# A change to a kernel

A Trainium2 kernel in Tile for eight cores. Each change is traced through the code before it is run; then its result is given, and at the end why.

## The inputs

From the reference program:

~~~python
D_MODEL = 1024
BATCH = 1
SEQ = 2048
DEPTH = 1
D_A = D_MODEL
D_B = D_MODEL
D_MIX = D_A + D_B
N_GROUPS_A = 8
N_HEADS_B = 8
HEAD_DIM_B = D_B // N_HEADS_B
CHUNK = 128
SHORT_CONV = 3
FILTER_EMB = 33
FILTER_HIDDEN = 64
DECAY_TARGET = 1e-2
FAST_DECAY_PCT = 0.3
SLOW_DECAY_PCT = 1.5
D_IN = 4 * D_A + 3 * D_B
EPS = 1e-6
kernel_name = "hyena_gmlp_parallel_hybrid_block"
_drawn_inputs = setup_float32
def setup_float32(seed: int = 0) -> dict:
    key = jax.random.key(0)
    ks = jax.random.split(key, 24)
    n = jax.random.normal
    f32 = jnp.float32
    return {
        "x": n(ks[0], (BATCH, SEQ, D_MODEL), f32),
        "pre_norm_w": 1.0 + 0.05 * n(ks[1], (D_MODEL,), f32),
        "w_in": n(ks[2], (D_MODEL, D_IN), f32) * D_MODEL ** -0.5,
        "conv_w": n(ks[3], (SHORT_CONV, 3 * D_A), f32) * SHORT_CONV ** -0.5,
        "conv_b": 0.01 * n(ks[4], (3 * D_A,), f32),
        "filt_w1": n(ks[5], (FILTER_EMB, FILTER_HIDDEN), f32) * FILTER_EMB ** -0.5,
        "filt_b1": 0.1 * n(ks[6], (FILTER_HIDDEN,), f32),
        "filt_freq1": 1.0 + 0.05 * n(ks[7], (FILTER_HIDDEN,), f32),
        "filt_w2": n(ks[8], (FILTER_HIDDEN, FILTER_HIDDEN), f32) * FILTER_HIDDEN ** -0.5,
        "filt_b2": 0.1 * n(ks[9], (FILTER_HIDDEN,), f32),
        "filt_freq2": 1.0 + 0.05 * n(ks[10], (FILTER_HIDDEN,), f32),
        "filt_w3": n(ks[11], (FILTER_HIDDEN, FILTER_HIDDEN), f32) * FILTER_HIDDEN ** -0.5,
        "filt_b3": 0.1 * n(ks[12], (FILTER_HIDDEN,), f32),
        "filt_freq3": 1.0 + 0.05 * n(ks[13], (FILTER_HIDDEN,), f32),
        "filt_w_out": n(ks[14], (FILTER_HIDDEN, 2 * D_A), f32) * FILTER_HIDDEN ** -0.5,
        "hyena_skip": 0.1 * n(ks[15], (D_A,), f32),
        "sgu_norm_w": 1.0 + 0.05 * n(ks[16], (D_B,), f32),
        "sgu_norm_b": 0.01 * n(ks[17], (D_B,), f32),
        "sgu_w": n(ks[18], (N_HEADS_B, CHUNK, CHUNK), f32) * CHUNK ** -0.5,
        "sgu_b": 1.0 + 0.05 * n(ks[19], (N_HEADS_B, CHUNK), f32),
        "w_out": n(ks[20], (D_MIX, D_MODEL), f32) * D_MIX ** -0.5,
        "post_norm_w": 1.0 + 0.05 * n(ks[21], (D_MODEL,), f32),
    }
def setup_float32(seed=0):
    import zlib
    import numpy as np
    out = dict(_drawn_inputs(seed))
    spreads = {}
    factors = {'conv_b': 59.329,
     'filt_w1': 2.876,
     'filt_b1': 8.0,
     'filt_freq1': 8.0,
     'filt_w2': 2.987,
     'filt_b2': 8.0,
     'filt_freq2': 8.0,
     'filt_w3': 2.784,
     'filt_b3': 8.0,
     'filt_freq3': 34.555,
     'sgu_norm_b': 8.0}
    for name, (base, spread) in spreads.items():
        noise = np.random.default_rng([zlib.crc32(name.encode()), seed]).standard_normal(out[name].shape)
        drawn = base * np.exp(spread * noise) if base else spread * noise
        out[name] = __import__('jax').numpy.asarray(drawn.astype(out[name].dtype))
    for name, factor in factors.items():
        out[name] = (out[name] * factor).astype(out[name].dtype)
    return out
def setup_inputs():
    return {k: jnp.asarray(v).astype(jnp.bfloat16) for k, v in setup_float32(0).items()}
~~~

## The kernel

This version passes the check below.

~~~python
import math
import ml_dtypes
import numpy as np
from concourse import bass, mybir
from concourse.libnrt import PhysicalAddress, get_dma_mask_from_physical, logical_to_physical_core_id
F32 = mybir.dt.float32
BF = mybir.dt.bfloat16
AF = mybir.ActivationFunctionType
ALU = mybir.AluOpType
ADD, SUB, MUL = ALU.add, ALU.subtract, ALU.mult
L, D = 2048, 1024
EPS = 1e-6
CORES = ("core_a", "core_b", "hbm")
GROUP = [list(range(8))]
MAGIC = 1.5 * 2.0**23
TWO_PI_DOWN = 6.283185
def input_shard_spec():
    return {
        "x": (None, CORES, None),
        "hyena_skip": (CORES,),
        "sgu_norm_w": (CORES,),
        "sgu_norm_b": (CORES,),
        "sgu_w": (CORES, None, None),
        "sgu_b": (CORES, None),
    }
def _tables():
    n = 4096
    k1 = np.arange(256)
    p = np.arange(128)
    ft = np.zeros((128, 8, 2, 512), np.float64)
    gt = np.zeros((128, 8, 4, 256), np.float64)
    n1 = np.arange(256)
    for n2 in range(8):
        for kt in range(2):
            th = 2 * np.pi * np.outer(8 * (kt * 128 + p) + n2, k1 + 0.5) / n
            ft[:, n2, kt, :256] = np.cos(th)
            ft[:, n2, kt, 256:] = -np.sin(th)
            th = 2 * np.pi * np.outer(kt * 128 + p + 0.5, 8 * n1 + n2) / n
            gt[:, n2, kt] = (2 / n) * np.cos(th)
            gt[:, n2, 2 + kt] = -(2 / n) * np.sin(th)
    f32 = np.float32
    bands = 16
    t = np.linspace(0.0, 1.0, L, dtype=f32)[:, None]
    w = (f32(2.0 * math.pi) * np.arange(L, dtype=f32)[:, None] / f32(L)).astype(f32)
    f = np.linspace(1e-4, bands - 1, bands, dtype=f32)[None, :]
    fw = (f * w).astype(f32)
    z = np.concatenate([t, np.cos(fw), -np.sin(fw)], axis=-1).astype(f32)
    z2 = np.zeros((97, 1024), f32)
    z2[0:33] = z[:1024].T
    z2[64:97] = z[1024:].T
    deltas = np.abs(np.linspace(math.log(1e-2) / 1.5, math.log(1e-2) / 0.3, D, dtype=f32)).astype(f32)
    t1 = (np.arange(L) / (L - 1)).astype(f32)
    def split(v):
        parts = []
        for _ in range(3):
            parts.append(v.astype(ml_dtypes.bfloat16).astype(f32))
            v = v - parts[-1]
        return parts
    tp, dp = split(t1[8 * p]), split(-deltas)
    decl = np.stack([tp[0], tp[0], tp[1], tp[0], tp[1], tp[2]] + [np.ones(128, f32)] * 3)
    decr = np.zeros((9, 16, D), f32)
    for i in range(16):
        cp = split(-deltas * t1[1024 * (i // 8) + i % 8])
        decr[:, i] = np.stack([dp[0], dp[1], dp[0], dp[2], dp[1], dp[0]] + cp)
    return (
        ft.astype(ml_dtypes.bfloat16),
        gt.astype(ml_dtypes.bfloat16),
        z2,
        decl.astype(ml_dtypes.bfloat16),
        decr.astype(ml_dtypes.bfloat16),
        np.eye(128, dtype=f32),
    )
def kernel(tc, ins, outs):
    nc = tc.nc
    V, S, P, T = nc.vector, nc.scalar, nc.gpsimd, nc.tensor
    out = outs[0]
    ft_np, gt_np, z2_np, decl_np, decr_np, cst_np = _tables()
    ft_d = nc.inline_tensor(ft_np, name="ftab")
    gt_d = nc.inline_tensor(gt_np, name="gtab")
    z2_d = nc.inline_tensor(z2_np, name="ztab")
    decl_d = nc.inline_tensor(decl_np, name="dltab")
    decr_d = nc.inline_tensor(decr_np, name="drtab")
    cst_d = nc.inline_tensor(cst_np, name="ctab")
    ET = mybir.EngineType
    SYNC = mybir.DependencyInfo(mybir.DependencyClass.Sync, mybir.DependencyReason.DATA)
    with tc.sbuf_pool(name="sb", bufs=1) as sb, tc.psum_pool(name="psp", bufs=8) as psp:
        def tl(name, shape, dt=BF, tag=None):
            return sb.tile(shape, dt, name=name, tag=tag or name)
        def ps(shape=(128, 512), dt=F32):
            return psp.tile(list(shape), dt, name="ps", tag="ps")
        with tc.manual_schedule(engines={ET.PE, ET.DVE, ET.Activation, ET.SP, ET.Pool}):
            xs = tl("xs", [128, 2, 1024])
            xv = ins["x"][0].rearrange("(q a) f -> q a f", a=2)
            for a in range(2):
                nc.sync.dma_start(out=xs[:, a], in_=xv[:, a])
            cst = tl("cst", [128, 128], F32)
            nc.scalar.dma_start(out=cst[:], in_=cst_d[:])
            z2 = tl("z2", [97, 128], F32)
            rows = tl("rows", [8, 128])
            rowsb = tl("rowsb", [6, 128])
            wsm = tl("wsm", [64, 3, 64])
            def vec2(E, i, nm):
                E.dma_start(
                    out=rowsb[i : i + 1].rearrange("p (h c) -> p h c", h=2),
                    in_=ins[nm][:].unsqueeze(0).unsqueeze(0).broadcast_to([1, 2, 64]),
                )
            nc.sync.dma_start(out=rows[:], in_=ins["pre_norm_w"][:].rearrange("(a c) -> a c", a=8))
            pid = nc.sync.partition_id()
            ch = bass.ds(pid * 128, 128)
            w_view = ins["w_in"].rearrange("(kt p) n -> p kt n", p=128)
            G_X0, G_X1, G_V, G_GATE, G_U, G_SV, G_SG = range(7)
            wg = {}
            def load_w(g, slot=None):
                wg[g] = tl(f"wg{g}", [128, 8, 128], tag=f"wgs{g if slot is None else slot}")
                return nc.sync.dma_start(out=wg[g][:], in_=w_view[:, :, bass.ds(pid * 128 + g * 1024, 128)])
            load_w(G_V)
            load_w(G_X1)
            for i, nm in enumerate(["filt_b1", "filt_freq1", "filt_b2", "filt_freq2", "filt_b3", "filt_freq3"]):
                vec2(P, i, nm)
            P.dma_start(out=wsm[0:33, 0], in_=ins["filt_w1"][:, :])
            for i in (1, 2):
                P.dma_start(out=wsm[:, i], in_=ins[f"filt_w{i + 1}"][:, :])
            nc.sync.dma_start(out=z2[:], in_=z2_d[:, ch])
            rowsc = tl("rowsc", [14, 128])
            nc.sync.dma_start(out=rowsc[0:9, :], in_=ins["conv_w"].rearrange("k (g c) -> (k g) c", g=3)[:, ch])
            nc.sync.dma_start(out=rowsc[9:12, :], in_=ins["conv_b"][:].rearrange("(g c) -> g c", g=3)[:, ch])
            nc.sync.dma_start(out=rowsc[12:13, :], in_=ins["hyena_skip"][:].unsqueeze(0))
            nc.sync.dma_start(out=rowsc[13:14, :], in_=ins["sgu_norm_w"][:].unsqueeze(0))
            dl = tl("dl", [9, 128])
            dr = tl("dr", [9, 16, 128], BF, "kx")
            nc.sync.dma_start(out=dl[:], in_=decl_d[:])
            nc.sync.dma_start(out=dr[:], in_=decr_d[:, :, ch])
            wo = tl("wo", [64, 2, 128])
            nc.sync.dma_start(out=wo[:], in_=ins["filt_w_out"].rearrange("j (d c) -> j d c", d=2)[:, :, ch])
            warm = tl("warm", [128, 512], BF, "f1")
            V.memset(warm[:], 0.0)
            epsc = tl("epsc", [128, 1], F32)
            V.memset(epsc[:], EPS)
            dummy = tl("dummy", [128, 1], F32)
            S.activation(out=dummy[:], in_=epsc[:], func=AF.Sqrt)
            wf = tl("wf", [128, 3, 128], F32)
            V.memset(wf[:], 0.0)
            pwarm = ps()
            def warmup(n):
                for _ in range(n):
                    T.matmul(pwarm[:], lhsT=warm[:, 0:128], rhs=warm[:], start=True, stop=True)
            warmup(8)
            mhalf = tl("mhalf", [128, 16], F32)
            P.memset(mhalf[:], -0.5)
            ones_c = tl("ones_c", [128, 1])
            P.memset(ones_c[:], 1.0)
            ones_r = tl("ones_r", [1, 128])
            P.memset(ones_r[:], 1.0)
            cA = [tl(f"cA{c}", [128, 2, 8, 129], tag=("cA2", "cA1")[c]) for c in range(2)]
            cB = [tl(f"cB{c}", [128, 2, 8, 128], tag=("cB2", "cB1")[c]) for c in range(2)]
            cC = [tl(f"cC{c}", [128, 2, 8]) for c in range(2)]
            ident = tl("ident", [128, 128])
            V.tensor_copy(ident[:], cst[:])
            junk = tl("junk", [128, 1024], tag="junk")
            ss = tl("ss", [128, 2, 2], F32)
            xn = tl("xn", [128, 2, 1024], tag="us")
            for a in range(2):
                S.activation(out=junk[:, 0:512], in_=xs[:, a, 0:512], func=AF.Square, accum_out=ss[:, 0, a : a + 1])
                xh = xs[:, a, 512:1024]
                V.scalar_tensor_tensor(xn[:, a, 512:1024], xh, 1.0, xh, MUL, MUL, accum_out=ss[:, 1, a : a + 1])
            V.tensor_tensor(ss[:, 0], ss[:, 0], ss[:, 1], ADD)
            rstd = tl("rstd", [128, 2], F32)
            S.activation(out=rstd[:], in_=ss[:, 0], func=AF.Sqrt, scale=1.0 / D, bias=epsc[:])
            pc = ps((128, 8), BF)
            T.transpose(pc[:], rows[:], ident[0:8, 0:8])
            warmup(4)
            prew = tl("prew", [128, 8], F32)
            frs = tl("frs", [128, 3], F32)
            bfr = tl("bfr", [128, 3], F32)
            S.activation(out=dummy[:], in_=epsc[:], func=AF.Exp)
            V.reciprocal(rstd[:], rstd[:])
            for a in range(2):
                V.tensor_scalar(xn[:, a], xs[:, a], rstd[:, a : a + 1], None, MUL)
            V.tensor_copy(prew[:], pc[:])
            hl = tl("hl", [128, 128])
            hs = [z2, tl("h0", [128, 128], F32), tl("h1", [128, 128], F32), hl]
            mar, mam = tl("mar", [128, 128], F32), tl("mam", [128, 128], F32)
            def mlp(i, mid=None):
                kk = 97 if i == 0 else 128
                p = ps((128, 128))
                T.matmul(p[:], lhsT=wf[0:kk, i], rhs=hs[i][0:kk], start=True, stop=True)
                S.activation(out=mar[:], in_=p[:], func=AF.Identity, scale=frs[:, i : i + 1], bias=bfr[:, i : i + 1])
                V.tensor_scalar(mam[:], mar[:], MAGIC, None, ADD)
                V.scalar_tensor_tensor(mar[:], mam[:], MAGIC, mar[:], SUB, SUB)
                if mid is not None:
                    mid()
                return S.activation(out=hs[i + 1][:], in_=mar[:], func=AF.Sin, scale=-TWO_PI_DOWN)
            mine = tl("mine", [128, 2, 8, 128])
            pts = [ps((128, 2, 256), BF) for q in range(4)]
            def xt(kt, a):
                T.transpose(
                    pts[kt // 2][:, kt % 2, a * 128 : a * 128 + 128], xn[:, a, kt * 128 : kt * 128 + 128], ident[:]
                )
            for kt in range(8):
                xt(kt, 0)
            for kt in range(8):
                xt(kt, 1)
            for c in range(2):
                for kt in range(8):
                    o = mine[:, c, kt].rearrange("p (q a) -> p a q", a=2)
                    i_ = pts[kt // 2][:, kt % 2].rearrange("p (a c q) -> p c a q", a=2, c=2)[:, c]
                    if kt // 2 % 2 == 0:
                        V.tensor_scalar(o, i_, prew[:, kt : kt + 1], None, MUL)
                    else:
                        S.activation(out=o, in_=i_, func=AF.Copy, scale=prew[:, kt : kt + 1])
            xg = tl("xg", [128, 16384], tag="xgall")
            xv = [
                xg[:, 0:8192].rearrange("p (k R f) -> p k R f", k=4, R=8),
                xg[:, 8192:].rearrange("p (k R f) -> p k R f", k=2, R=8),
            ]
            def tok(t, j):
                return t.rearrange("p (R c i) -> p c R i", R=8, c=2)[:, j // 2, j % 2 * 4 : j % 2 * 4 + 4]
            def rk(p):
                return p.rearrange("p (R i) -> p R i", R=4)
            def sub(t):
                return t.rearrange("p (s i) -> p s i", i=128)
            def xcols(c, kt, rs):
                n = 2 if c == 0 else 4
                return xv[c][:, kt // n, rs, kt % n * 128 : kt % n * 128 + 128]
            def proj(g, j, p, kts=range(8)):
                for kt in kts:
                    T.matmul(
                        p[:], lhsT=wg[g][:, kt], rhs=xcols(j // 2, kt, slice(j % 2 * 4, j % 2 * 4 + 4)), start=(kt == 0),
                        stop=(kt == 7),
                    )
            GI = {G_V: 0, G_X1: 1}
            def blk(t, g, j):
                return t[j // 2][:, GI[g], j % 2 * 4 : j % 2 * 4 + 4]
            def conv_piece(g, j):
                p = ps()
                proj(g, j, p)
                conv_evac(g, j, p)
            def conv_evac(g, j, p):
                pv = rk(p[:])
                A, B, C = (blk(t, g, j) for t in (cA, cB, cC))
                S.activation(out=B, in_=pv, func=AF.Identity, scale=colb[:, 3 + g : 4 + g], bias=colb[:, 9 + g : 10 + g])
                S.activation(out=A[:, :, 1:129], in_=pv, func=AF.Copy, scale=colb[:, g : g + 1])
                S.activation(out=C, in_=pv[:, :, 0], func=AF.Copy, scale=colb[:, 6 + g : 7 + g])
                b = B[:, :, 0:127]
                V.scalar_tensor_tensor(b, pv[:, :, 1:128], colb[:, 6 + g : 7 + g], b, MUL, ADD)
            def conv_edge():
                def add(o, x, y):
                    V.tensor_tensor(o, x, y, ADD)
                (A0_, A1_), (B0_, B1_), (C0_, C1_) = cA, cB, cC
                add(B0_[:, :, :, 127], B0_[:, :, :, 127], C1_[:])
                add(B1_[:, :, 0:7, 127], B1_[:, :, 0:7, 127], C0_[:, :, 1:8])
                add(A1_[:, :, :, 0], A0_[:, :, :, 128], B1_[:, :, :, 0])
                add(A0_[:, :, 1:8, 0], A1_[:, :, 0:7, 128], B0_[:, :, 1:8, 0])
                V.tensor_copy(A0_[:, :, 0, 0], B0_[:, :, 0, 0])
                for A, B in zip(cA, cB):
                    add(A[:, :, :, 127], A[:, :, :, 127], B[:, :, :, 127])
                uc = u[:].rearrange("p (R c i) -> p c R i", R=8, c=2)
                for c in range(2):
                    V.tensor_tensor(
                        uc[:, c, :, 0:128:127], cA[c][:, 0, :, 0:128:127], cA[c][:, 1, :, 0:128:127], MUL
                    )
            u = tl("u", [128, 2048])
            def conv_in(E, g, j):
                a = blk(cA, g, j)[:, :, 1:127]
                E.tensor_tensor(a, a, blk(cB, g, j)[:, :, 1:127], ADD)
            def piece_sums(j):
                for g in (G_V, G_X1):
                    conv_in(V if j == 3 and g == G_X1 else P, g, j)
                (V if j == 3 else P).tensor_tensor(
                    tok(u[:], j)[:, :, 1:127], blk(cA, G_V, j)[:, :, 1:127], blk(cA, G_X1, j)[:, :, 1:127], MUL
                )
            sd = tl("sd", [128, 2, 8, 2, 128])
            def taps(kt, n2):
                ph = ps((128, 2, 2, 128))
                for j in range(2):
                    T.matmul(
                        ph[:, j].rearrange("p d c -> p (d c)"),
                        lhsT=h3[64 * kt : 64 * kt + 64, n2 + j :: 8],
                        rhs=wsd[64 * kt : 64 * kt + 64].rearrange("p d c -> p (d c)"),
                        start=True, stop=True,
                    )
                V.tensor_tensor(
                    sd[:, kt, n2 : n2 + 2], ph[:],
                    dec[:, kt * 8 + n2 : kt * 8 + n2 + 2].unsqueeze(2).broadcast_to([128, 2, 2, 128]), MUL,
                )
            h3g = tl("h3", [128, 8, 128], tag="junk2")
            h3 = h3g[:].rearrange("p r i -> p (r i)")
            outs_x = [xv[0][:, k] for k in range(4)] + [xv[1][:, k] for k in range(2)]
            srcs_x = [mine[:, 0, 2 * k : 2 * k + 2].rearrange("p k i -> p (k i)") for k in range(4)]
            srcs_x += [mine[:, 1, 4 * k : 4 * k + 4].rearrange("p k i -> p (k i)") for k in range(2)]
            with tc.collective(replica_groups=GROUP, shared_outs=outs_x + [h3g[:]], sems=7) as cc:
                for i, (o, i_) in enumerate(zip(outs_x, srcs_x)):
                    cc.remote_dma_broadcast_einops(o, i_, remote_sem=cc.sems[i], repeat="R p f -> S p R f")
                for hh in range(2):
                    V.tensor_copy(wf[64 * hh : 64 * hh + 33, 0, 64 * hh : 64 * hh + 64], wsm[0:33, 0])
                pcb = ps((128, 6), BF)
                T.transpose(pcb[:], rowsb[:], ident[0:6, 0:6])
                warmup(3)
                dec = tl("dec", [128, 16, 128])
                pds = []
                for q in range(4):
                    pd = ps()
                    T.matmul(
                        pd[:], lhsT=dl[:], rhs=dr[:, 4 * q : 4 * q + 4].rearrange("p a b -> p (a b)"), start=True, stop=True
                    )
                    pds.append(pd)
                pcc = ps((128, 14), BF)
                T.transpose(pcc[:], rowsc[:], ident[0:14, 0:14])
                for q in range(4):
                    S.activation(out=dec[:, 4 * q : 4 * q + 4].rearrange("p a b -> p (a b)"), in_=pds[q][:], func=AF.Exp)
                colb = tl("colb", [128, 14], F32)
                cols = tl("cols", [128, 6], F32)
                V.tensor_copy(cols[:], pcb[:])
                V.tensor_scalar(frs[:], cols[:, 1:6:2], 1.0 / (2.0 * math.pi), None, MUL)
                V.tensor_tensor(bfr[:], cols[:, 0:6:2], frs[:], MUL)
                V.tensor_copy(colb[:], pcc[:])
                mlp(0)
                for hh in range(2):
                    V.tensor_copy(wf[64 * hh : 64 * hh + 64, 1:3, 64 * hh : 64 * hh + 64], wsm[:, 1:3])
                for i, o in enumerate(outs_x):
                    cc.wait_inc(cc.sems[i], 16, acquire=[o])
                p0 = {(g, j): ps() for g in (G_V, G_X1) for j in range(2)}
                def part(g, k):
                    for j in range(2):
                        proj(g, j, p0[(g, j)], (2 * k, 2 * k + 1))
                part(G_V, 0)
                part(G_X1, 0)
                part(G_V, 1)
                mlp(1)
                part(G_X1, 1)
                part(G_V, 2)
                sin3 = mlp(2)
                part(G_V, 3)
                part(G_X1, 2)
                part(G_X1, 3)
                cc.remote_dma_broadcast_einops(h3g[:], hl[:], remote_sem=cc.sems[6], repeat="R p f -> S p R f")
                cc.wait_inc(cc.sems[6], 16, acquire=[h3g[:]])
            for g in (G_V, G_X1):
                for j in range(2):
                    conv_evac(g, j, p0[(g, j)])
            for j in range(2):
                piece_sums(j)
            ft = tl("ft", [128, 8, 2, 512])
            for q in range(4):
                d = nc.sync.dma_start(out=ft[:, 2 * q : 2 * q + 2], in_=ft_d[:, 2 * q : 2 * q + 2])
                if q == 0:
                    tc.add_manual_dep(d.ins, sin3.ins.name, SYNC, reason="bulk loads follow the gather")
            for g in (G_SV, G_SG, G_U):
                load_w(g)
            sgw = tl("sgw", [128, 128])
            nc.sync.dma_start(out=sgw[:], in_=ins["sgu_w"][0])
            nbb = tl("nbb", [128, 128])
            nc.sync.dma_start(out=nbb[:], in_=ins["sgu_norm_b"][:].unsqueeze(0).broadcast_to([128, 128]))
            sgb = tl("sgb", [1, 128])
            nc.sync.dma_start(out=sgb[:], in_=ins["sgu_b"][:, :])
            wv = ins["w_out"].rearrange("(a p) n -> p a n", p=128)
            KV = tl("KV", [128, 2, 2, 8, 2, 128])
            def filt_dft(n2, ms=range(4)):
                for m in ms:
                    pk = ps((128, 2, 2, 128))
                    for j in range(2):
                        one = n2 + j in (0, 4)
                        d = slice(m // 2, m // 2 + 1) if one else slice(0, 2)
                        for kt in range(2):
                            T.matmul(
                                pk[:, j, d].rearrange("p d c -> p (d c)"),
                                lhsT=ft[:, n2 + j, kt, m * 128 : m * 128 + 128],
                                rhs=sd[:, kt, n2 + j, d].rearrange("p d c -> p (d c)"),
                                start=(kt == 0), stop=(kt == 1),
                            )
                    if n2 in (0, 4):
                        S.copy(KV[:, m // 2, m % 2, n2, m // 2], pk[:, 0, m // 2])
                        S.copy(KV[:, m // 2, m % 2, n2 + 1], pk[:, 1])
                    else:
                        S.copy(KV[:, m // 2, m % 2, n2 : n2 + 2], pk[:])
            R2 = math.sqrt(0.5)
            NP = 24
            STRIPS = ((V, 0, 128 - NP), (P, 128 - NP, 128))
            bft = {}
            for nm, n, tag in (
                ("a", 4, "f1"), ("b", 4, "f2"), ("cx", 4, "bcx"), ("bx", 4, "bbx"), ("cd", 2, "cd"), ("dd", 2, "dd"),
                ("pq", 2, "pq"), ("fg", 2, "fg"), ("fh", 2, "cd"),
            ):
                bft[nm] = (n, tag)
            def dft8(E, lo, hi, A, B, x_t, key, swap=False):
                r, i = (1, 0) if swap else (0, 1)
                w = hi - lo
                pool_s = "" if E is V else "p"
                def tt(o, p, q, op):
                    E.tensor_tensor(o, p, q, op)
                def ten(nm):
                    n, tag = bft[nm]
                    return sb.tile([128, 2, 2, n, w], BF, name=f"{key}{nm}{pool_s}", tag=f"{tag}{pool_s}")
                def at(t, ri, l, n=1):
                    return t[:, ri, :, l : l + n]
                def ab(t, l, n=1):
                    return t[:, :, :, l : l + n].rearrange("p a b n w -> p (a b) n w")
                def xa(ri, l, n=1):
                    return x_t[:, ri, :, l : l + n, lo:hi]
                def xab(l, n=1):
                    return x_t[:, :, :, l : l + n, lo:hi].rearrange("p a b n w -> p (a b) n w")
                aa, bb = ten("a"), ten("b")
                for o, op in ((aa, ADD), (bb, SUB)):
                    for ri in range(2):
                        tt(at(o, ri, 0, 4), A(ri, 0, 4), A(ri, 4, 4), op)
                if B is None:
                    ax, bx = aa, bb
                else:
                    ax, bx = ten("cx"), ten("bx")
                    for ri in range(2):
                        tt(at(ax, ri, 1), B(ri, 1, 1), B(ri, 5, 1), ADD)
                        tt(at(ax, ri, 3), B(ri, 3, 1), B(ri, 7, 1), ADD)
                        tt(at(bx, ri, 1, 3), B(ri, 1, 3), B(ri, 5, 3), SUB)
                cd, dd, pq = ten("cd"), ten("dd"), ten("pq")
                tt(ab(cd, 0, 2), ab(aa, 0, 2), ab(aa, 2, 2), ADD)
                tt(xab(0), ab(cd, 0), ab(cd, 1), ADD)
                tt(xab(4), ab(cd, 0), ab(cd, 1), SUB)
                tt(ab(dd, 0), ab(aa, 0), ab(aa, 2), SUB)
                tt(ab(dd, 1), ab(ax, 1), ab(ax, 3), SUB)
                tt(ab(pq, 0), ab(bb, 1), ab(bb, 3), SUB)
                tt(ab(pq, 1), ab(bx, 1), ab(bx, 3), ADD)
                E.tensor_scalar(
                    pq[:].rearrange("p a b c d -> p (a b c d)"), pq[:].rearrange("p a b c d -> p (a b c d)"), R2, None, MUL
                )
                tt(xa(r, 2), at(dd, r, 0), at(dd, i, 1), ADD)
                tt(xa(i, 2), at(dd, i, 0), at(dd, r, 1), SUB)
                tt(xa(r, 6), at(dd, r, 0), at(dd, i, 1), SUB)
                tt(xa(i, 6), at(dd, i, 0), at(dd, r, 1), ADD)
                fg, fh = ten("fg"), ten("fh")
                tt(at(fg, r, 0), at(bb, r, 0), at(bx, i, 2), ADD)
                tt(at(fg, i, 0), at(bb, i, 0), at(bx, r, 2), SUB)
                tt(at(fg, r, 1), at(bb, r, 0), at(bx, i, 2), SUB)
                tt(at(fg, i, 1), at(bb, i, 0), at(bx, r, 2), ADD)
                tt(at(fh, r, 0), at(pq, r, 0), at(pq, i, 1), ADD)
                tt(at(fh, i, 0), at(pq, i, 0), at(pq, r, 1), SUB)
                tt(at(fh, r, 1), at(pq, r, 0), at(pq, i, 1), SUB)
                tt(at(fh, i, 1), at(pq, r, 1), at(pq, i, 0), ADD)
                tt(xab(1), ab(fg, 0), ab(fh, 0), ADD)
                tt(xab(5), ab(fg, 0), ab(fh, 0), SUB)
                tt(xab(3), ab(fg, 1), ab(fh, 1), SUB)
                tt(xab(7), ab(fg, 1), ab(fh, 1), ADD)
            wsd = tl("wsd", [128, 2, 128])
            for hh in range(2):
                V.tensor_tensor(wsd[64 * hh : 64 * hh + 64, 0], wo[:, 0], wo[:, 1], ADD)
                V.tensor_tensor(wsd[64 * hh : 64 * hh + 64, 1], wo[:, 0], wo[:, 1], SUB)
            pv2 = [ps(), ps()]
            for kts in (range(4), range(4, 8)):
                for j in range(2):
                    proj(G_V, 2 + j, pv2[j], kts)
            for kt in range(2):
                taps(kt, 0)
            fix = tl("fix", [1, 128], F32)
            V.tensor_tensor(fix[:], sd[0:1, 0, 0, 0], sd[0:1, 0, 0, 1], ADD)
            V.tensor_scalar(sd[0:1, 0, 0], fix[:].unsqueeze(1).broadcast_to([1, 2, 128]), 0.5, None, MUL)
            for j in range(2):
                conv_evac(G_V, 2 + j, pv2[j])
            conv_piece(G_X1, 2)
            piece_sums(2)
            for n2 in (4, 2):
                for kt in range(2):
                    taps(kt, n2)
            conv_piece(G_X1, 3)
            for kt in range(2):
                taps(kt, 6)
            piece_sums(3)
            conv_edge()
            load_w(G_X0, G_V)
            load_w(G_GATE, G_X1)
            woutb = tl("woutb", [128, 8, 1024])
            nc.sync.dma_start(out=woutb[:], in_=wv[:, 8:16])
            post = tl("post", [128, 1024])
            nc.sync.dma_start(out=post[:], in_=ins["post_norm_w"][:].unsqueeze(0).broadcast_to([128, 1024]))
            for n2 in (0, 4, 2):
                filt_dft(n2)
            filt_dft(6, range(2))
            ut = tl("ut", [128, 2, 8, 128])
            for kt in range(2):
                pt = ps((128, 8, 128), BF)
                for n2 in range(8):
                    T.transpose(pt[:, n2], u[:, kt * 1024 + n2 : kt * 1024 + 1024 : 8], ident[:])
                V.tensor_copy(ut[:, kt], pt[:])
            filt_dft(6, range(2, 4))
            kx = tl("kx", [128, 2, 2, 8, 128])
            for E, lo, hi in STRIPS:
                dft8(
                    E, lo, hi, lambda ri, l, n: KV[:, ri, :, l : l + n, ri, lo:hi],
                    lambda ri, l, n: KV[:, ri, :, l : l + n, 1 - ri, lo:hi], kx, "kd",
                )
            va = tl("va", [128, 2, 2, 8, 128])
            for m in range(4):
                for nh in range(2):
                    pv = ps((128, 4, 128))
                    for j in range(4):
                        n2 = nh * 4 + j
                        for kt in range(2):
                            T.matmul(
                                pv[:, j], lhsT=ft[:, n2, kt, m * 128 : m * 128 + 128], rhs=ut[:, kt, n2],
                                start=(kt == 0), stop=(kt == 1),
                            )
                    S.copy(va[:, m // 2, m % 2, nh * 4 : nh * 4 + 4], pv[:])
            wouta = tl("wouta", [128, 8, 1024], tag="ft")
            nc.sync.dma_start(out=wouta[:], in_=wv[:, 0:8])
            gt = tl("gt", [128, 8, 4, 256], tag="KV")
            for hh in range(2):
                nc.sync.dma_start(out=gt[:, 4 * hh : 4 * hh + 4], in_=gt_d[:, 4 * hh : 4 * hh + 4])
            ux = tl("ux", [128, 2, 2, 8, 128])
            for E, lo, hi in STRIPS:
                dft8(E, lo, hi, lambda ri, l, n: va[:, ri, :, l : l + n, lo:hi], None, ux, "ud")
            ptw = ps((128, 128), BF)
            T.transpose(ptw[:], sgw[:], ident[:])
            sgwt = tl("sgwt", [128, 128])
            S.copy(sgwt[:], ptw[:])
            mv = tl("mv", [128, 16, 2], F32)
            st6 = tl("st6", [128, 16, 6], F32)
            sgv = tl("sgv", [128, 16, 128], tag="cB1")
            for q in range(4):
                pv = ps((128, 4, 128))
                for j in range(4):
                    cc_ = q * 4 + j
                    for kt in range(8):
                        T.matmul(
                            pv[:, j], lhsT=xcols(cc_ % 2, kt, cc_ // 2), rhs=wg[G_SV][:, kt], start=(kt == 0), stop=(kt == 7)
                        )
                S.copy(sgv[:, q * 4 : q * 4 + 4], pv[:])
            A0, B0, C0 = (
                tl("cA0", [128, 2050], tag="cA1"), tl("cB0", [128, 2048]), tl("cC0", [128, 2050], tag="mine")
            )
            P.memset(A0[:, 0:1], 0.0)
            P.memset(C0[:, 2048:2049], 0.0)
            def x0_piece(j):
                p = ps()
                proj(G_X0, j, p)
                pv = rk(p[:])
                S.activation(
                    out=tok(B0[:], j), in_=pv, func=AF.Identity, scale=colb[:, 3:4], bias=colb[:, 9:10]
                )
                S.activation(out=tok(A0[:, 1:2049], j), in_=pv, func=AF.Copy, scale=colb[:, 0:1])
                S.activation(out=tok(C0[:, 0:2048], j), in_=pv, func=AF.Copy, scale=colb[:, 6:7])
            x0_piece(0)
            pb = ps((128, 128))
            T.matmul(pb[:], lhsT=nbb[:], rhs=sgwt[:], start=True, stop=False)
            T.matmul(pb[:], lhsT=ones_r[:], rhs=sgb[:], start=False, stop=True)
            bias_t = tl("bias_t", [128, 128], F32)
            S.copy(bias_t[:], pb[:])
            sdf = sd[:].rearrange("p a b c d -> p (a b c d)")
            S.activation(out=sdf, in_=sdf, func=AF.Abs)
            for j in range(1, 4):
                x0_piece(j)
            for c in range(16):
                V.bn_stats(st6[:, c], sgv[:, c])
            for c in range(16):
                V.bn_aggr(mv[:, c], st6[:, c])
            rs = tl("rs", [128, 16], F32)
            V.tensor_scalar(rs[:], mv[:, :, 1], EPS, None, ADD)
            rs2 = tl("rs2", [128, 16], F32)
            yx = tl("yx", [128, 2, 2, 8, 128], tag="va")
            for E, lo, hi in STRIPS:
                sfx = "" if E is V else "p"
                w = hi - lo
                mm = [
                    sb.tile([128, 2, 8, w], BF, name=f"m{k}{sfx}", tag=f"{tag}{sfx}")
                    for k, tag in enumerate(("f1", "f2", "bcx", "bbx"))
                ]
                def z(t, ri):
                    return t[:, ri, :, :, lo:hi]
                E.tensor_tensor(mm[0][:], z(ux, 0), z(kx, 0), MUL)
                E.tensor_tensor(mm[1][:], z(ux, 1), z(kx, 1), MUL)
                E.tensor_tensor(z(yx, 0), mm[0][:], mm[1][:], SUB)
                E.tensor_tensor(mm[2][:], z(ux, 0), z(kx, 1), MUL)
                E.tensor_tensor(mm[3][:], z(ux, 1), z(kx, 0), MUL)
                E.tensor_tensor(z(yx, 1), mm[2][:], mm[3][:], ADD)
            P.tensor_tensor(rs2[:], rs[:], mhalf[:], ALU.pow)
            nmr = tl("nmr", [128, 16], F32)
            V.scalar_tensor_tensor(nmr[:], mv[:, :, 0], -1.0, rs2[:], MUL, MUL)
            wx = tl("wx", [128, 2, 2, 8, 128], tag="ux")
            for E, lo, hi in STRIPS:
                dft8(E, lo, hi, lambda ri, l, n: yx[:, ri, :, l : l + n, lo:hi], None, wx, "yd", swap=True)
            V.tensor_tensor(sd[:, :, :, 0], sd[:, :, :, 0], sd[:, :, :, 1], ALU.max)
            V.tensor_tensor(A0[:, 0:2048], A0[:, 0:2048], B0[:], ADD)
            V.tensor_tensor(A0[:, 0:2048], A0[:, 0:2048], C0[:, 1:2049], ADD)
            us = tl("us", [128, 2048])
            S.activation(out=us[:], in_=u[:], func=AF.Copy, scale=colb[:, 12:13])
            gate = tl("gate", [128, 2048], tag="cA2")
            for j in range(4):
                p = ps()
                proj(G_SG, j, p)
                S.activation(out=tok(gate[:], j), in_=rk(p[:]), func=AF.Silu)
            for c in range(16):
                S.activation(
                    out=sgv[:, c], in_=sgv[:, c], func=AF.Identity, scale=rs2[:, c : c + 1], bias=nmr[:, c : c + 1]
                )
            hyx = tl("hyx", [128, 2, 2048], tag="kx")
            hg = hyx[:, 0]
            ya_all = hyx[:, 1].rearrange("p (a r f) -> p a r f", a=2, r=8)
            for j in range(4):
                p = ps()
                proj(G_GATE, j, p)
                S.activation(out=tok(hg, j), in_=rk(p[:]), func=AF.Silu)
                V.tensor_tensor(tok(hg, j), tok(A0[:, 0:2048], j), tok(hg, j), MUL)
            pl1 = ps((128, 1))
            for i in range(16):
                T.matmul(pl1[:], lhsT=sd[:, i // 8, i % 8, 0], rhs=ones_c[:], start=(i == 0), stop=(i == 15))
            il1 = tl("il1", [128, 1], F32)
            V.tensor_scalar(il1[:], pl1[:], EPS, None, ADD)
            V.reciprocal(il1[:], il1[:])
            y1 = tl("y1", [128, 2, 1024], tag="ut")
            usv = us[:].rearrange("p (n m a) -> p a m n", a=2, m=4)
            gxv = hg.rearrange("p (q a) -> p a q", a=2)
            yb = tl("yb", [128, 2048], tag="sd")
            mix = tl("mix", [128, 2048], tag="f2")
            for tb in range(4):
                sl = slice(tb * 512, tb * 512 + 512)
                pmx = ps((128, 4, 128))
                for j in range(4):
                    T.matmul(pmx[:, j], lhsT=sgv[:, tb * 4 + j], rhs=sgwt[:], start=True, stop=True)
                V.scalar_tensor_tensor(
                    mix[:, sl].rearrange("p (a b) -> p a b", a=4), pmx[:], colb[:, 13:14],
                    bias_t[:].unsqueeze(1).broadcast_to([128, 4, 128]), MUL, ADD,
                )
            yb_all = tl("yb_all", [128, 2, 8, 128], tag="dec")
            with tc.collective(
                replica_groups=GROUP, shared_outs=[ya_all[:, a] for a in range(2)] + [yb_all[:, a] for a in range(2)],
                sems=4,
            ) as cc:
                def inverse(a):
                    y1v = y1[:, a].rearrange("p (n m) -> p m n", m=4)
                    for nh in range(2):
                        py = ps((128, 2, 256))
                        for j in range(2):
                            n2 = 2 * (nh * 2 + j) + a
                            for m in range(4):
                                T.matmul(
                                    py[:, j], lhsT=wx[:, m // 2, m % 2, n2], rhs=gt[:, n2, m], start=(m == 0), stop=(m == 3)
                                )
                        V.scalar_tensor_tensor(
                            y1v[:, nh * 2 : nh * 2 + 2], py[:], il1[:], usv[:, a, nh * 2 : nh * 2 + 2], MUL, ADD
                        )
                    V.tensor_tensor(y1[:, a], y1[:, a], gxv[:, a], MUL)
                    cc.remote_dma_broadcast_einops(
                        ya_all[:, a], y1[:, a], remote_sem=cc.sems[a], rearrange="R p (S f) -> S p R f", strict_dest=True
                    )
                inverse(0)
                V.tensor_tensor(mix[:], mix[:], gate[:], MUL)
                ybt = yb[:].rearrange("p (a R c i) -> p c R i a", a=2, R=8, c=2)
                for j in range(4):
                    p = ps()
                    proj(G_U, j, p)
                    V.tensor_tensor(
                        ybt[:, j // 2, j % 2 * 4 : j % 2 * 4 + 4], p[:].rearrange("p (R i a) -> p R i a", R=4, a=2),
                        tok(mix[:], j).rearrange("p R (i a) -> p R i a", a=2), MUL,
                    )
                for a in range(2):
                    cc.remote_dma_broadcast_einops(
                        yb_all[:, a], yb[:, a * 1024 : a * 1024 + 1024], remote_sem=cc.sems[2 + a],
                        rearrange="R p (S f) -> S p R f", strict_dest=True,
                    )
                inverse(1)
                cc.wait_inc(cc.sems[0], 16, acquire=[ya_all[:, 0]])
                cc.wait_inc(cc.sems[2], 16, acquire=[yb_all[:, 0]])
                cc.wait_inc(cc.sems[1], 16, acquire=[ya_all[:, 1]])
                cc.wait_inc(cc.sems[3], 16, acquire=[yb_all[:, 1]])
            S.activation(out=dummy[:], in_=epsc[:], func=AF.Sqrt)
            S.activation(out=dummy[:], in_=epsc[:], func=AF.Sqrt)
            ob = tl("ob", [128, 2, 1024], tag="cA1")
            yp = tl("yp", [128, 2, 1024], tag="us")
            ss2 = tl("ss2", [128, 2, 3], F32)
            sr = tl("sr", [128, 2], F32)
            for a in range(2):
                po = [ps((128, w)) for w in (512, 256, 256)]
                chunks = ((0, 512), (512, 768), (768, 1024))
                def out_mm(c, src, w, first):
                    lo, hi = chunks[c]
                    for R in range(8):
                        T.matmul(
                            po[c][:], lhsT=src[:, a, R], rhs=w[:, R, lo:hi], start=(first and R == 0),
                            stop=(not first and R == 7), skip_group_check=True,
                        )
                for c in range(3):
                    out_mm(c, ya_all, wouta, True)
                for c, (lo, hi) in enumerate(chunks):
                    out_mm(c, yb_all, woutb, False)
                    S.activation(out=junk[:, lo:hi], in_=po[c][:], func=AF.Square, accum_out=ss2[:, a, c : c + 1])
                    if c < 2:
                        V.tensor_tensor(yp[:, a, lo:hi], po[c][:], post[:, lo:hi], MUL)
                    if c == 1:
                        sb_a = ss2[:, a, 0:1]
                        V.tensor_tensor(sb_a, sb_a, ss2[:, a, 1:2], ADD)
                        V.tensor_scalar(sb_a, sb_a, 1.0 / D, EPS, MUL, ADD)
                S.activation(out=sr[:, a : a + 1], in_=ss2[:, a, 2:3], func=AF.Sqrt, scale=1.0 / D, bias=ss2[:, a, 0:1])
                V.reciprocal(sr[:, a : a + 1], sr[:, a : a + 1])
                S.activation(out=yp[:, a, 768:1024], in_=po[2][:], func=AF.Copy, scale=sr[:, a : a + 1])
                V.scalar_tensor_tensor(ob[:, a, 0:512], yp[:, a, 0:512], sr[:, a : a + 1], xs[:, a, 0:512], MUL, ADD)
                V.scalar_tensor_tensor(
                    ob[:, a, 512:768], yp[:, a, 512:768], sr[:, a : a + 1], xs[:, a, 512:768], MUL, ADD
                )
                V.tensor_tensor(yp[:, a, 768:1024], yp[:, a, 768:1024], post[:, 768:1024], MUL)
                V.tensor_tensor(ob[:, a, 768:1024], yp[:, a, 768:1024], xs[:, a, 768:1024], ADD)
        og = tl("og", [128, 2, 2, 8, 512], tag="xgall")
        ov = out[0].rearrange("(r q a) (h f) -> q a h r f", r=8, a=2, h=2)
        with tc.collective(
            replica_groups=GROUP, shared_outs=[og[:, a, h] for a in range(2) for h in range(2)], sems=4
        ) as cc:
            for arm in tc.SwitchCoreId([ET.Pool, ET.SP], n=512):
                r = arm.logical % 8
                base = arm.logical - r
                phys = [logical_to_physical_core_id(base + q, arm.node_id_4, trn_type="TRN2") for q in range(8)]
                pa = PhysicalAddress.from_phys(phys[0], node_id=arm.node_id_4)
                masks = [get_dma_mask_from_physical(q, phys[0]) for q in phys]
                bits = [bin(q).count("1") for q in masks]
                if r == 0:
                    cc.remote_dma(
                        og[:, 0, 0, 0, 0:2], xs[:, 0, 0:2], remote_sem=cc.sems[0], pid=pa.pnc, routing_id=pa.rid,
                        dma_engine_mask=masks[0],
                    )
                    for a in range(2):
                        nc.sync.dma_start(out=ov[:, a, :, 0], in_=ob[:, a].rearrange("p (h f) -> p h f", h=2))
                        for h in range(2):
                            cc.wait_inc(cc.sems[2 * a + h], sum(bits[a + h > 0 :]), acquire=[og[:, a, h]])
                            nc.sync.dma_start(out=ov[:, a, h, 1:8], in_=og[:, a, h, 1:8])
                else:
                    for a in range(2):
                        for h in range(2):
                            cc.remote_dma(
                                og[:, a, h, r], ob[:, a, h * 512 : h * 512 + 512], remote_sem=cc.sems[2 * a + h],
                                pid=pa.pnc, routing_id=pa.rid, dma_engine_mask=masks[r],
                            )
~~~

## The check

Each version is built for the chip and then run in the instruction-level simulator with its race detector on. The run must end, and the outputs must be finite and agree with the reference within bounds. A version can fail by a data race, a semaphore race, a deadlock, NaN or inf, wrong values, a read of memory that it has not written, or a refusal by the build. The simulator fills memory that was never written with NaN and refuses most reads of bytes that still belong to an earlier tile. Tile gives a tile its slot at its first write; tiles of one tag take their slots in the order in which the code first writes them, while other ready work may be reordered; a deadlock over slots is found when the kernel is built.

## Change 1, to the kernel above

~~~diff
--- before.py
+++ after.py
@@ -145,8 +145,6 @@
                 for _ in range(n):
                     T.matmul(pwarm[:], lhsT=warm[:, 0:128], rhs=warm[:], start=True, stop=True)
             warmup(8)
-            mhalf = tl("mhalf", [128, 16], F32)
-            P.memset(mhalf[:], -0.5)
             ones_c = tl("ones_c", [128, 1])
             P.memset(ones_c[:], 1.0)
             ones_r = tl("ones_r", [1, 128])
@@ -308,6 +306,7 @@
                 T.transpose(pcc[:], rowsc[:], ident[0:14, 0:14])
                 for q in range(4):
                     S.activation(out=dec[:, 4 * q : 4 * q + 4].rearrange("p a b -> p (a b)"), in_=pds[q][:], func=AF.Exp)
+                S.activation(out=dummy[:], in_=epsc[:], func=AF.Silu)
                 colb = tl("colb", [128, 14], F32)
                 cols = tl("cols", [128, 6], F32)
                 V.tensor_copy(cols[:], pcb[:])
@@ -335,6 +334,10 @@
                 part(G_X1, 3)
                 cc.remote_dma_broadcast_einops(h3g[:], hl[:], remote_sem=cc.sems[6], repeat="R p f -> S p R f")
                 cc.wait_inc(cc.sems[6], 16, acquire=[h3g[:]])
+            wsd = tl("wsd", [128, 2, 128])
+            for hh in range(2):
+                V.tensor_tensor(wsd[64 * hh : 64 * hh + 64, 0], wo[:, 0], wo[:, 1], ADD)
+                V.tensor_tensor(wsd[64 * hh : 64 * hh + 64, 1], wo[:, 0], wo[:, 1], SUB)
             for g in (G_V, G_X1):
                 for j in range(2):
                     conv_evac(g, j, p0[(g, j)])
@@ -439,10 +442,6 @@
                 tt(xab(5), ab(fg, 0), ab(fh, 0), SUB)
                 tt(xab(3), ab(fg, 1), ab(fh, 1), SUB)
                 tt(xab(7), ab(fg, 1), ab(fh, 1), ADD)
-            wsd = tl("wsd", [128, 2, 128])
-            for hh in range(2):
-                V.tensor_tensor(wsd[64 * hh : 64 * hh + 64, 0], wo[:, 0], wo[:, 1], ADD)
-                V.tensor_tensor(wsd[64 * hh : 64 * hh + 64, 1], wo[:, 0], wo[:, 1], SUB)
             pv2 = [ps(), ps()]
             for kts in (range(4), range(4, 8)):
                 for j in range(2):
@@ -521,6 +520,8 @@
                         T.matmul(
                             pv[:, j], lhsT=xcols(cc_ % 2, kt, cc_ // 2), rhs=wg[G_SV][:, kt], start=(kt == 0), stop=(kt == 7)
                         )
+                sda = sd[:, q // 2, q % 2 * 4 : q % 2 * 4 + 4].rearrange("p a b c -> p (a b c)")
+                S.activation(out=sda, in_=sda, func=AF.Abs)
                 S.copy(sgv[:, q * 4 : q * 4 + 4], pv[:])
             A0, B0, C0 = (
                 tl("cA0", [128, 2050], tag="cA1"), tl("cB0", [128, 2048]), tl("cC0", [128, 2050], tag="mine")
@@ -542,8 +543,6 @@
             T.matmul(pb[:], lhsT=ones_r[:], rhs=sgb[:], start=False, stop=True)
             bias_t = tl("bias_t", [128, 128], F32)
             S.copy(bias_t[:], pb[:])
-            sdf = sd[:].rearrange("p a b c d -> p (a b c d)")
-            S.activation(out=sdf, in_=sdf, func=AF.Abs)
             for j in range(1, 4):
                 x0_piece(j)
             for c in range(16):
@@ -553,6 +552,8 @@
             rs = tl("rs", [128, 16], F32)
             V.tensor_scalar(rs[:], mv[:, :, 1], EPS, None, ADD)
             rs2 = tl("rs2", [128, 16], F32)
+            S.activation(out=rs2[:], in_=rs[:], func=AF.Sqrt)
+            S.activation(out=dummy[:], in_=epsc[:], func=AF.Silu)
             yx = tl("yx", [128, 2, 2, 8, 128], tag="va")
             for E, lo, hi in STRIPS:
                 sfx = "" if E is V else "p"
@@ -569,13 +570,13 @@
                 E.tensor_tensor(mm[2][:], z(ux, 0), z(kx, 1), MUL)
                 E.tensor_tensor(mm[3][:], z(ux, 1), z(kx, 0), MUL)
                 E.tensor_tensor(z(yx, 1), mm[2][:], mm[3][:], ADD)
-            P.tensor_tensor(rs2[:], rs[:], mhalf[:], ALU.pow)
+            V.reciprocal(rs2[:], rs2[:])
             nmr = tl("nmr", [128, 16], F32)
             V.scalar_tensor_tensor(nmr[:], mv[:, :, 0], -1.0, rs2[:], MUL, MUL)
             wx = tl("wx", [128, 2, 2, 8, 128], tag="ux")
             for E, lo, hi in STRIPS:
                 dft8(E, lo, hi, lambda ri, l, n: yx[:, ri, :, l : l + n, lo:hi], None, wx, "yd", swap=True)
-            V.tensor_tensor(sd[:, :, :, 0], sd[:, :, :, 0], sd[:, :, :, 1], ALU.max)
+            P.tensor_tensor(sd[:, :, :, 0], sd[:, :, :, 0], sd[:, :, :, 1], ALU.max)
             V.tensor_tensor(A0[:, 0:2048], A0[:, 0:2048], B0[:], ADD)
             V.tensor_tensor(A0[:, 0:2048], A0[:, 0:2048], C0[:, 1:2049], ADD)
             us = tl("us", [128, 2048])
@@ -608,15 +609,6 @@
             gxv = hg.rearrange("p (q a) -> p a q", a=2)
             yb = tl("yb", [128, 2048], tag="sd")
             mix = tl("mix", [128, 2048], tag="f2")
-            for tb in range(4):
-                sl = slice(tb * 512, tb * 512 + 512)
-                pmx = ps((128, 4, 128))
-                for j in range(4):
-                    T.matmul(pmx[:, j], lhsT=sgv[:, tb * 4 + j], rhs=sgwt[:], start=True, stop=True)
-                V.scalar_tensor_tensor(
-                    mix[:, sl].rearrange("p (a b) -> p a b", a=4), pmx[:], colb[:, 13:14],
-                    bias_t[:].unsqueeze(1).broadcast_to([128, 4, 128]), MUL, ADD,
-                )
             yb_all = tl("yb_all", [128, 2, 8, 128], tag="dec")
             with tc.collective(
                 replica_groups=GROUP, shared_outs=[ya_all[:, a] for a in range(2)] + [yb_all[:, a] for a in range(2)],
@@ -640,6 +632,15 @@
                         ya_all[:, a], y1[:, a], remote_sem=cc.sems[a], rearrange="R p (S f) -> S p R f", strict_dest=True
                     )
                 inverse(0)
+                for tb in range(4):
+                    sl = slice(tb * 512, tb * 512 + 512)
+                    pmx = ps((128, 4, 128))
+                    for j in range(4):
+                        T.matmul(pmx[:, j], lhsT=sgv[:, tb * 4 + j], rhs=sgwt[:], start=True, stop=True)
+                    V.scalar_tensor_tensor(
+                        mix[:, sl].rearrange("p (a b) -> p a b", a=4), pmx[:], colb[:, 13:14],
+                        bias_t[:].unsqueeze(1).broadcast_to([128, 4, 128]), MUL, ADD,
+                    )
                 V.tensor_tensor(mix[:], mix[:], gate[:], MUL)
                 ybt = yb[:].rearrange("p (a R c i) -> p c R i a", a=2, R=8, c=2)
                 for j in range(4):
~~~

### Trace

1. Hunks in order.
   - (a) `mhalf` and its memset go (64 bytes per partition).
   - (b) A ScalarE `Silu` of `epsc` into `dummy` is added after the four `dec` Exps.
   - (c, d) The `wsd` tile and its four VectorE ops move from after the `dft8` definition to directly after the first collective.
   - (e, f) The whole-`sd` Abs becomes four quarter Abs inside the `q` loop that fills `sgv`.
   - (g) ScalarE now writes `rs2` as Sqrt of `rs`, followed by a `dummy` Silu.
   - (h) The Pool `pow` becomes `V.reciprocal(rs2[:], rs2[:])`, and the `sd` max moves from VectorE to Pool.
   - (i, j) The `pmx`/`mix` loop moves into the second collective, after `inverse(0)`. Tags involved: `ps`, `f2`.

2. `mhalf`: does any reader remain? Its only printed use was `P.tensor_tensor(rs2[:], rs[:], mhalf[:], ALU.pow)`, and that line is removed too. No name is left dangling.

3. First added Silu. `dummy` is F32 [128,1]. Its earlier writers are the Sqrt and Exp on the same engine, and nothing reads it for a result. `epsc` was filled by `V.memset(epsc[:], EPS)` before the first activation. Its neighbours on ScalarE are the last `dec` Exp and the Identity of `mlp(0)`, which waits on `frs`/`bfr` from VectorE; those come from `pcb`, not from `dummy`. Could the switch of function leave Sin or Exp with the wrong table? The Trainium skill's ScalarE page says that the compiler back end puts a load before every activation that needs one, so the cost is time only. Silu of 1e-6 is finite.

4. `wsd` earlier: are its bytes ready? It reads `wo`, loaded by `nc.sync.dma_start(out=wo[:], ...)` near the top, and `wsd` has its own tag with one tile. For hh=0 the output is at partitions 0..63, for hh=1 at 64..127; both inputs are `wo` at partitions 0..63, so the two SBUF inputs start in the same quadrant. Only `taps` reads `wsd`, through the closure at call time: the first call is `taps(0, 0)`, after `pv2`, later than the new definition. Does VectorE stall in a way that starves PSUM? Before it, `p0` holds four slots awaiting `conv_evac`; the wsd ops need only the `wo` load, issued on SP ahead of everything that depends on the gather. No cycle.

5. Quarter Abs, by indices. `sd` is [128,2,8,2,128].
   - q=0: `sd[:, 0, 0:4]`; q=1: `sd[:, 0, 4:8]`; q=2: `sd[:, 1, 0:4]`; q=3: `sd[:, 1, 4:8]`.
   - Each is [128,4,2,128], contiguous, 1024 elements, so `"p a b c -> p (a b c)"` is formable. The union is all 4096 elements, each covered once.

   Does an Abs overtake a reader of signed taps? The readers are `filt_dft(0)`, `(4)`, `(2)`, and `filt_dft(6)` in two parts, all in the code before the `va` loop. Their ScalarE copies precede the Abs on the same queue, and Tile adds the wait on the matmuls that read `sd`. The `fix` writes are earlier still. Nothing later wants the sign.

   Could Abs ahead of `S.copy(sgv...)` block TensorE? The Abs needs matmuls that are already earlier in TensorE's order, so it always proceeds.

6. `rs2`. `rs` is `mv[:, :, 1] + EPS`, written by VectorE before the new `S.activation(out=rs2[:], in_=rs[:], func=AF.Sqrt)`. All 16 columns are written, so `V.reciprocal` reads only written bytes. The value is 1/sqrt(var+EPS), the same quantity as the pow with -0.5. EPS was already added, so a bias is not needed and none is given.

   Accuracy: the ScalarE page gives Sqrt a measured error of 58 ULP over [1,2), far below bf16 rounding.

   Deadlock question. ScalarE now waits for VectorE's `rs`. VectorE reaches `rs` after the `ud` `dft8`, then bn_stats over `sgv`. `va`, `sgv` and the `x0_piece` evacuations are all ScalarE work printed before the Sqrt. So VectorE's path to `rs` needs nothing later on ScalarE. In the other direction, `V.reciprocal` waits for the Sqrt; VectorE has the `yx` strip before it, which needs `ux`, `kx` and the slot of `va`, all from VectorE/Pool work. Then `nmr`, and only afterwards do ScalarE's sgv Identity ops read `rs2` and `nmr`. The Sqrt write and in-place reciprocal are a cross-engine pair on one tile, which Tile orders. TensorE may fill PSUM with `proj(G_SG)` and `proj(G_GATE)` while ScalarE waits, up to eight slots, but no op on the path to `rs` still needs a later matmul. Acyclic.

7. Max on Pool. Operands are `sd[:, :, :, 0]` and `sd[:, :, :, 1]`, each [128,2,8,128] bf16 with steps 2048, 256, 1: SBUF only, so the ban on Pool touching PSUM is not met. Output equals the first input exactly, element for element. Is max a legal Pool operation? The GPSIMD page lists elementwise add/mul/max only as slower there than on VectorE, not as impossible. Each core handles the same 16 partitions in and out, so the warning about cross-core reads between successive Pool instructions does not bite; the preceding producers of `sd` are ScalarE Abs, and Tile supplies that wait.

   The reader is the `pl1` matmul over `sd[:, i // 8, i % 8, 0]`, later in code, so it waits for Pool. max(|a+b|, |a-b|) remains |a|+|b|. Pool gets there after its `yd` strip, whose inputs do not involve `pl1`. `yb` takes the `sd` slot at its first write inside the collective, after `pl1`'s last read; that release depends on TensorE passing `pl1`, which it does before `inverse(0)`.

8. `mix` in the collective. The order of `f2` tiles is the `b` of kd, the `b` of ud, `m1`, the `b` of yd, then `mix`. Moving `mix`'s first write after `inverse(0)` puts no other `f2` tile before it, and `inverse` writes only `y1`, PSUM and, by its broadcast, `ya_all`. So the order of first writes is kept.

   PSUM by hand: `inverse(0)` takes two `py`, then tb=0..3 take four `pmx`, then four for `G_U`, then two for `inverse(1)`. Each is released by a VectorE op in that same order, so eight slots cannot lock. tb=0 writes mix 0..511, tb=2 1024..1535, tb=3 1536..2047; the whole 2048 is written before `V.tensor_tensor(mix[:], mix[:], gate[:], MUL)`. `sgv`, `sgwt`, `bias_t` and `colb` are written earlier, and no tile takes their tags in between (`cA2` is `gate`; `cB1`'s last tile is `sgv`). In `pmx` each 128-column matmul has start and stop, so a cleared bit in the bank hurts no open group.

   Remote waits: does the move put a local wait behind a peer? The four `cc.wait_inc` remain at the end, after both broadcasts of each kind. The `ya_all[:, 0]` broadcast still needs only `y1[:, 0]`, now issued before `mix`. Its destination `hyx[:, 1]` is not touched by the moved loop. The readiness exchange inside the collective is not printed, but the shared outs and their code position at entry are the same, and the moved ops neither read nor write them.

9. Space: no tile grows, and 64 bytes per partition are freed.

10. Weighing. No step leaves a fault. The riskiest new access is ScalarE's in-order Sqrt of `rs` feeding the in-place reciprocal; it closes on `V.tensor_scalar(rs[:], mv[:, :, 1], EPS, None, ADD)` preceding it with all of its inputs produced earlier. The next risk is the max on Pool, should a build check dislike it; its SBUF bf16 operands give no printed ground for that. The forecast is that the version passes.

Verdict before the run: it passes the check (chance of passing: 90 in 100).

### Result

The version was refused by the build.

~~~text
AssertionError: tensor_tensor on nc.gpsimd: max with in0 dt.bfloat16, in1 dt.bfloat16 and out dt.bfloat16 has no Pool-engine datapath: with a floating-point out the Pool engine runs only pow, or add, subtract and mult on floating-point inputs (neuron-cc: NCC_IBIR766 "the Pool engine only supports pow/add/subtract/mult for float TensorTensor", or NCC_IXCG966 / NCC_IXCG083 when in0 is a 32- or 64-bit integer); use nc.vector.tensor_tensor
~~~

## Trying a fix

The build refuses one Pool instruction: a `tensor_tensor` with `max` whose two inputs and output are all bfloat16. By the message, with a floating-point output Pool runs only `pow`, or add, subtract and mult on floating-point inputs. The only `max` in the kernel is `P.tensor_tensor(sd[:, :, :, 0], sd[:, :, :, 0], sd[:, :, :, 1], ALU.max)`, and `sd` takes the default dtype `BF`. The change set it off by turning `V.` into `P.` on that line; step 7 of the trace reasoned from the placement of the operands and a speed table. The repair must supply an engine that has `max`, after the four quarter Abs and before the `pl1` matmuls. VectorE in the same place does both and keeps the rest of the change. The other Pool `tensor_tensor` calls, in `conv_in`, `piece_sums` and the `STRIPS` loops, use only `ADD`, `SUB` and `MUL` on bfloat16, so none repeats the slip.

~~~diff
--- before.py
+++ after.py
@@ -577,5 +577,5 @@
             for E, lo, hi in STRIPS:
                 dft8(E, lo, hi, lambda ri, l, n: yx[:, ri, :, l : l + n, lo:hi], None, wx, "yd", swap=True)
-            P.tensor_tensor(sd[:, :, :, 0], sd[:, :, :, 0], sd[:, :, :, 1], ALU.max)
+            V.tensor_tensor(sd[:, :, :, 0], sd[:, :, :, 0], sd[:, :, :, 1], ALU.max)
             V.tensor_tensor(A0[:, 0:2048], A0[:, 0:2048], B0[:], ADD)
             V.tensor_tensor(A0[:, 0:2048], A0[:, 0:2048], C0[:, 1:2049], ADD)
~~~

VectorE ran this same line in the passing version, so the refusal goes. The max waits only for the quarter Abs ops, which ScalarE issues before the Sqrt that VectorE has already waited for, so no cycle arises. No tile or byte is added. What remains is a fault the refusal hid, in the Sqrt and reciprocal pair or in the moved `mix` loop; steps 6 and 8 hold on a recount, so a pass is likely. Chance of passing: 91 in 100.

The patched version passed the check.

The run confirms that the refusal came from this one line and that the rest of the change passes with it; the patched version was not run on a chip. The patch cures the fault for the check. It gives up one part of the change, the move of the max to Pool. By the code, another place in VectorE's order between the quarter Abs and the `pl1` matmuls would also do.

## Why change 1 failed

The rule comes from the builder: for a floating-point output, Pool's `tensor_tensor` operations are a short list, and max is not on it. The refusal falls on the instruction itself, whatever the order, slots or timing of the rest. Before the change the max stood on `V`, and Pool's own `tensor_tensor` calls kept to the listed operations, the removed `ALU.pow` among them.

On a chip. The build refuses this version, so no program exists and nothing reaches a chip.

The trace in hindsight. Step 7 went wrong. It asked "Is max a legal Pool operation?" and closed with "The GPSIMD page lists elementwise add/mul/max only as slower there than on VectorE, not as impossible". A row that advises VectorE on grounds of speed was taken as permission to run the operation on Pool in bfloat16. The code gave a hint: before the change every floating-point `tensor_tensor` on Pool was add, subtract, mult or pow, and the only max was on `V`. That hint is not proof; the builder's rule decides.

Step 10 named "the max on Pool, should a build check dislike it" as the second risk, yet dismissed it.

Step 8 said that the shared outs and their code position at the collective's entry are the same and that the moved ops neither read nor write them; that part holds. Its finding that eight slots cannot lock holds as well, as far as the patched version shows, since it keeps the same move and passed.

To carry over. When a change moves an elementwise operation to the Pool engine, check the operation together with its dtypes against what that engine accepts: per the message, a `tensor_tensor` there with a floating-point output may be only pow, or add, subtract and mult on floating-point inputs. A page's remark that the operation is slower on Pool does not show that it is allowed.
